# A change to a kernel

A Trainium2 kernel in Tile for eight cores. Each change is traced through the code before it is run; then its result is given, and at the end why.

## The inputs

From the reference program:

~~~python
D_MODEL = 2048
BATCH = 1
SEQ = 256
DEPTH = 2
N_MIXERS = 2
GLA_HEADS = 4
GLA_DK = D_MODEL // 2
GLA_DV = D_MODEL
GLA_DK_HEAD = GLA_DK // GLA_HEADS
GLA_DV_HEAD = GLA_DV // GLA_HEADS
GLA_RANK = 16
GLA_TAU = 16.0
GLA_CHUNK = 64
FOX_HEADS = 16
FOX_HEAD_DIM = D_MODEL // FOX_HEADS
FOX_Q_BLOCK = 128
D_FF = 5632
CONV_WIDTH = 3
NORM_EPS = 1e-6
MOD_SCALE = 0.1
kernel_name = "hybrid_gla_fox_convffn_adaln"
_drawn_inputs = setup_float32
def setup_float32(seed: int = 0) -> dict:
    key = jax.random.key(0)
    ks = jax.random.split(key, 24)
    n_gla = (DEPTH + 1) // 2
    n_fox = DEPTH // 2
    f32 = jnp.float32
    def w(k, shape, fan_in, scale=1.0):
        return (scale * fan_in ** -0.5) * jax.random.normal(k, shape, f32)
    def gain(k, shape):
        return 1.0 + 0.05 * jax.random.normal(k, shape, f32)
    gla_in = 2 * GLA_DK + 2 * GLA_DV + GLA_RANK
    fox_in = 4 * D_MODEL + FOX_HEADS
    return {
        "x": jax.random.normal(ks[0], (BATCH, SEQ, D_MODEL), f32),
        "c": jax.random.normal(ks[1], (BATCH, D_MODEL), f32),
        "w_mod": w(ks[2], (DEPTH, D_MODEL, 6 * D_MODEL), D_MODEL, MOD_SCALE),
        "b_mod": 0.02 * jax.random.normal(ks[3], (DEPTH, 6 * D_MODEL), f32),
        "norm_mix": gain(ks[4], (DEPTH, D_MODEL)),
        "norm_ffn": gain(ks[5], (DEPTH, D_MODEL)),
        "gla_w_in": w(ks[6], (n_gla, D_MODEL, gla_in), D_MODEL),
        "gla_w_gate": w(ks[7], (n_gla, GLA_RANK, GLA_DK), GLA_RANK),
        "gla_b_gate": 0.1 * jax.random.normal(ks[8], (n_gla, GLA_DK), f32),
        "gla_norm": gain(ks[9], (n_gla, GLA_DV)),
        "gla_w_out": w(ks[10], (n_gla, GLA_DV, D_MODEL), GLA_DV),
        "fox_w_in": w(ks[11], (n_fox, D_MODEL, fox_in), D_MODEL),
        "fox_b_f": 3.0 + 0.5 * jax.random.normal(ks[12], (n_fox, FOX_HEADS), f32),
        "fox_q_norm": gain(ks[13], (n_fox, FOX_HEAD_DIM)),
        "fox_k_norm": gain(ks[14], (n_fox, FOX_HEAD_DIM)),
        "fox_w_out": w(ks[15], (n_fox, D_MODEL, D_MODEL), D_MODEL),
        "ffn_w_up": w(ks[16], (DEPTH, D_MODEL, 2 * D_FF), D_MODEL),
        "ffn_conv_w": w(ks[17], (DEPTH, CONV_WIDTH, 2 * D_FF), CONV_WIDTH),
        "ffn_conv_b": 0.02 * jax.random.normal(ks[18], (DEPTH, 2 * D_FF), f32),
        "ffn_w_down": w(ks[19], (DEPTH, D_FF, D_MODEL), D_FF),
        "norm_final": gain(ks[20], (D_MODEL,)),
    }
def setup_float32(seed=0):
    import zlib
    import numpy as np
    out = dict(_drawn_inputs(seed))
    spreads = {}
    factors = {'fox_q_norm': 8.0, 'fox_k_norm': 8.0, 'ffn_conv_b': 3.043}
    for name, (base, spread) in spreads.items():
        noise = np.random.default_rng([zlib.crc32(name.encode()), seed]).standard_normal(out[name].shape)
        drawn = base * np.exp(spread * noise) if base else spread * noise
        out[name] = __import__('jax').numpy.asarray(drawn.astype(out[name].dtype))
    for name, factor in factors.items():
        out[name] = (out[name] * factor).astype(out[name].dtype)
    return out
def setup_inputs():
    return {k: jnp.asarray(v).astype(jnp.bfloat16) for k, v in setup_float32(0).items()}
~~~

## The kernel

This version passes the check below. Parts that the changes do not touch are left out, as marked.

~~~python
import numpy as np
import ml_dtypes
from concourse import mybir, bass
F32 = mybir.dt.float32
BF = mybir.dt.bfloat16
AF = mybir.ActivationFunctionType
OP = mybir.AluOpType
ALL8 = ("core_a", "core_b", "hbm")
HEAD4 = ("core_a", "core_b")
EPS = 1e-6
GROUPS = [list(range(8))]
T = 128
def input_shard_spec():
    return {
        "x": (None, None, ALL8),
        "norm_mix": (None, ALL8),
        "norm_ffn": (None, ALL8),
        "norm_final": (ALL8,),
        "gla_norm": (None, ALL8),
        "gla_w_gate": (None, None, HEAD4),
        "gla_b_gate": (None, HEAD4),
        "gla_w_out": (None, ALL8, None),
        "fox_w_out": (None, ALL8, None),
        "fox_b_f": (None, ALL8),
        "ffn_w_down": (None, ALL8, None),
    }
class PS:
    def __init__(self, tile, bank):
        self.tile, self.bank = tile, bank
    def __getitem__(self, k):
        return self.tile[k]
class Thread:
    def __init__(self, gen, prio):
        self.gen, self.prio, self.cond, self.fin = gen, prio, lambda: 0, 0.0
class Clocked:
    def __init__(self, k, eng, fixed, per):
        self._k, self._e, self._fixed, self._per, self.free, self._last = k, eng, fixed, per, 0.0, None
    def __getattr__(self, name):
        f = getattr(self._e, name)
        if name in ("dma_start", "partition_id", "preload_act_table_set"):
            return f
        def call(out, *a, **kw):
            n = int(np.prod(out.shape[1:]))
            th, k = self._k.cur, self._k
            dep = th.fin if k.last_eng is not self else 0.0
            start = max(self.free, k.t, dep)
            self.free = start + self._fixed + self._per * n + (150 if "scale" in kw and not isinstance(kw["scale"], float) else 0)
            th.fin = max(th.fin, self.free + 120)
            k.last_eng = self
            return f(out, *a, **kw)
        return call
class Proxy:
    def __init__(self, nc, vector, scalar):
        self._nc, self.vector, self.scalar = nc, vector, scalar
    def __getattr__(self, name):
        return getattr(self._nc, name)
class K:
    NB = 8
    WINDOW = 4
    NS = {"w4": 16, "up": 8, "dnr": 1, "wa": 1}
    def __init__(self, tc, ins, outs):
        nc = tc.nc
        self.cur, self.last_eng = Thread(None, 0), None
        self.dve, self.act_e = Clocked(self, nc.vector, 110, 1.04), Clocked(self, nc.scalar, 110, 0.83)
        self.tc, self.nc, self.ins, self.out = tc, Proxy(nc, self.dve, self.act_e), ins, outs[0]
        self.wd = []
        self.t = 0.0
        self.ev = {}
        self.free_banks = list(range(self.NB))
        self.pool_free = self.dma_free = 0.0
        self.W, self.slot, self.cnt = {}, {}, {}
        self.left, self.fins = {}, {}
    def drive(self, threads):
        while threads:
            best, nxt = None, None
            for th in threads:
                w = th.cond()
                if w is None:
                    continue
                if w <= self.t:
                    if best is None or th.prio < best.prio:
                        best = th
                elif nxt is None or w < nxt:
                    nxt = w
            if best is None:
                if nxt is None:
                    raise RuntimeError("no thread can run")
                self.t = nxt
                continue
            self.cur, self.last_eng = best, None
            try:
                r = next(best.gen)
            except StopIteration:
                threads.remove(best)
                continue
            best.cond = lambda: 0
            if not isinstance(r, tuple):
                self.t += r
                best.fin = self.t + 120
            elif r[0] == "lat":
                best.cond = lambda w=self.t + r[1]: w
            elif r[0] == "fin":
                best.cond = lambda w=best.fin: w
            elif r[0] == "spawn":
                th = Thread(r[1], r[2])
                th.fin = best.fin
                threads.append(th)
            elif r[0] == "until":
                best.cond = lambda w=r[1]: w
            elif r[0] == "ev":
                best.cond = lambda n=r[1]: self.ev.get(n)
            elif r[0] == "pr":
                best.prio = r[1]
            elif r[0] == "bank":
                best.cond = lambda n=r[1]: 0 if len(self.free_banks) >= n else None
    def set(self, name, lat=0):
        self.ev[name] = self.t + lat
    def set_fin(self, name):
        self.ev[name] = self.cur.fin
    def room(self, *engs):
        while max(e.free for e in engs) > self.t + 200:
            yield ("until", max(e.free for e in engs) - 200)
    def ps(self, shape, dtype, name, keep=0):
        yield ("bank", 1 + keep)
        b = self.free_banks.pop(0)
        t = self.pp.tile(shape, dtype, tag=f"ps{b}", name=name, bufs=1)
        t_ = PS(t, b)
        return t_
    def rel(self, *tiles):
        for t in tiles:
            self.free_banks.append(t.bank)
    def wload(self, out, in_):
        if out.shape[0] == 128 and len(out.shape) == 3 and out.shape[1] == 8:
            for j in (0, 4):
                self.wload1(out[:, j:j + 4], in_[:, j:j + 4])
        elif len(out.shape) == 2 and out.shape[1] == 2048:
            for j in (0, 1024):
                self.wload1(out[:, j:j + 1024], in_[:, j:j + 1024])
        else:
            self.wload1(out, in_)
    def wload1(self, out, in_):
        d = self.nc.sync.dma_start(out=out, in_=in_)
        if len(self.wd) >= self.WINDOW:
            self.tc.add_manual_dep(
                d.ins, self.wd[-self.WINDOW].ins.name,
                mybir.DependencyInfo(mybir.DependencyClass.Sync, mybir.DependencyReason.DATA),
                reason="stream window")
        self.wd.append(d)
        return d
    def loader(self):
        for key, tag, shape, src in self.loads():
            if tag is None:
                src()
                self.set("late", 3000)
                continue
            i = self.cnt.get(tag, 0)
            self.cnt[tag] = i + 1
            n = self.NS[tag]
            if i >= n:
                yield ("ev", f"free:{tag}:{i - n}")
            if tag == "dnr":
                t, dst = self.dnr, self.dnr[0:64, :]
            elif tag == "wa":
                t = self.wa
                dst = t[:, :, 0:16] if i == 0 else t[:, :, 0:2]
            else:
                t = self.wp.tile(shape, BF, tag=f"{tag}{i % n}", name=key, bufs=1)
                dst = t[:]
            if tag == "up":
                dst = t[:].rearrange("p k (g c) -> p k g c", g=2)
                for j in range(2):
                    self.wload(dst[:, j], src(j))
            else:
                self.wload(dst, src)
            self.W[key], self.slot[key] = t, f"free:{tag}:{i}"
            size = 2 * 128 * int(np.prod(shape[1:]))
            self.dma_free = max(self.dma_free, self.t + 1400) + size / 330
            self.ev["w:" + key] = self.dma_free + 1500
            yield ("lat", 0)
    def wfree(self, *keys):
        for k in keys:
            self.ev[self.slot[k]] = self.t
    def loads(self):
        ins, pid, hid = self.ins, self.pid, self.hid
        def mod(l, i):
            src = ins["w_mod"][l, :, bass.ds(pid * 256 + 2048 * i, 256)].rearrange("(p k) c -> p k c", k=16)
            for h in range(2):
                yield f"m{l}{i}{h}", "w4", [128, 8, 256], src[:, 8 * h:8 * h + 8, :]
        def cols(w, col, name):
            src = w[:, bass.ds(col, 256)].rearrange("(k p) c -> p k c", p=128)
            for h in range(2):
                yield f"{name}{h}", "w4", [128, 8, 256], src[:, 8 * h:8 * h + 8, :]
        def out(w, name):
            for k in range(2):
                yield f"{name}{k}", "w4", [128, 2048], w[128 * k:128 * k + 128, :]
        for l in range(2):
            yield from mod(l, 0)
            yield from mod(l, 1)
            if l == 0:
                yield None, None, None, self.late_loads
            if l == 0:
                wi = ins["gla_w_in"][0]
                yield "wa0", "wa", [128, 16, 16], wi[:, 6144:6160].rearrange("(k p) c -> p k c", p=128)
                base = [hid * 256, hid * 256 + 1024, pid * 256 + 2048, pid * 256 + 4096]
            else:
                wi = ins["fox_w_in"][0]
                yield "wa1", "wa", [128, 16, 2], wi[:, bass.ds(pid * 2 + 8192, 2)].rearrange("(k p) c -> p k c", p=128)
                base = [pid * 256 + 2048 * i for i in range(4)]
            for i in (3, 2, 0, 1):
                yield from cols(wi, base[i], f"i{l}{i}")
            yield from out(ins["gla_w_out" if l == 0 else "fox_w_out"][0], f"o{l}")
            yield from mod(l, 2)
            yield from mod(l, 3)
            yield from mod(l, 4)
            for c in range(8):
                yield f"u{l}{c}", "up", [128, 2, 1408], lambda j, c=c, l=l: ins["ffn_w_up"][l][
                    256 * c + 128 * j:256 * c + 128 * j + 128, :].rearrange("p (g c) -> p g c", g=2)[
                        :, :, bass.ds(pid * 704, 704)]
            wd = ins["ffn_w_down"][l]
            for k in range(5):
                yield f"d{l}{k}", "w4", [128, 2048], wd[128 * k:128 * k + 128, :]
            yield f"d{l}5", "dnr", [64, 2048], wd[640:704, :]
            yield from mod(l, 5)
    def setup(self, cp, pp):
        nc, ins = self.nc, self.ins
        pid = nc.sync.partition_id()
        self.pid = pid
# ... lines 228 to 238 left out
        cb = cp.tile([128, 640], BF, name="cb")
        q.dma_start(out=cb[:], in_=nc.inline_tensor(cst, name="cst_bf")[:, :])
        ct = cp.tile([128, 16], BF, name="ct")
        q.dma_start(out=ct[:], in_=ins["c"][0, :].rearrange("(p k) -> p k", p=128))
        xt = self.apool.tile([128, 2, 256], BF, tag="Sb00", name="xt", bufs=1)
        q.dma_start(out=xt[:], in_=ins["x"][0].rearrange("(h p) d -> p h d", p=128))
        R = 14
        rows = cp.tile([R, 256], BF, name="rows")
# ... lines 247 to 254 left out
        tbl = nc.inline_tensor(tb, name="cst_sel")
# ... lines 256 to 258 left out
        self.onesb = cp.tile([128, 128], BF, name="onesb")
        nc.vector.memset(self.onesb[:], 1.0)
        self.onesf = cp.tile([128, 128], F32, name="onesf")
        nc.vector.memset(self.onesf[:], 1.0)
        self.epst = cp.tile([128, 1], F32, name="epst")
        nc.vector.memset(self.epst[:], EPS)
        e = cp.tile([128, 16], F32, name="ce")
        nc.scalar.activation(e[:], ct[:], AF.Exp, scale=-1.0)
        self.cond = cp.tile([128, 16], BF, name="cond")
        self.sig_tail(e[:])
        self.xs = [cp.tile([128, 2, T], F32, name=f"xs{i}") for i in range(2)]
        for h in range(2):
            pt = pp.tile([128, 2, T], BF, tag=f"ps{h}", name="ptx", bufs=1)
# ... lines 272 to 275 left out
        cols = cp.tile([128, 2, R], F32, name="cols")
        pt = pp.tile([128, 2, R], BF, tag="ps2", name="ptc", bufs=1)
# ... lines 278 to 281 left out
        cols1 = cp.tile([128, 2, R], F32, name="cols1")
        nc.vector.tensor_scalar(cols1[:], cols[:], 1.0, None, OP.add)
        self.cols1 = cols1
        late = cp.tile([8, 256], BF, name="late")
        nc.vector.memset(late[:], 0.0)
        def late_loads():
            q = nc.sync
            selc = cp.tile([128, 1], F32, name="selc")
            q.dma_start(out=selc[:], in_=tbl[bass.ds(pid, 1), :].rearrange("o p -> p o"))
            q.dma_start(out=self.wg[0:16, :], in_=ins["gla_w_gate"][0])
            q.dma_start(out=late[0:1, :], in_=ins["gla_b_gate"][:, :])
            q.dma_start(out=late[1:2, :], in_=ins["gla_norm"][:, :])
            q.dma_start(out=late[2:4, :], in_=ins["norm_ffn"][:, :])
            q.dma_start(out=late[4:5, :], in_=ins["norm_final"][:].rearrange("(o d) -> o d", o=1))
            q.dma_start(out=late[5:6, 0:128], in_=ins["fox_q_norm"][:, :])
            q.dma_start(out=late[6:7, 0:128], in_=ins["fox_k_norm"][:, :])
            q.dma_start(out=late[7:8, 0:2], in_=ins["fox_b_f"][:, :])
            crow = []
            for l in range(2):
                cr = self.apool.tile([4, 1408], BF, tag=f"ysend{l}", name=f"cr{l}", bufs=1)
                q.dma_start(out=cr[0:3, :].rearrange("w (g c) -> w g c", g=2),
                            in_=ins["ffn_conv_w"][l].rearrange("w (g c) -> w g c", g=2)[:, :, bass.ds(pid * 704, 704)])
                q.dma_start(out=cr[3:4, :].rearrange("w (g c) -> w g c", g=2),
                            in_=ins["ffn_conv_b"][l:l + 1].rearrange("w (g c) -> w g c", g=2)[:, :, bass.ds(pid * 704, 704)])
                crow.append(cr)
            self.late = selc, late, crow
        self.late_loads = late_loads
        self.srow = [cp.tile([128, T], F32, name=f"srow{i}") for i in range(2)]
        for r_ in self.srow:
            nc.gpsimd.memset(r_[:], 0.0)
        self.nsr = 0
        self.wa = cp.tile([128, 16, 128], BF, name="wa")
        nc.gpsimd.memset(self.wa[:], 0.0)
        self.wg = cp.tile([128, 256], BF, name="wg")
        nc.gpsimd.memset(self.wg[:], 0.0)
        self.act = [cp.tile([128, 6, T], BF, name=f"act{i}") for i in range(2)]
        for a in self.act:
            nc.gpsimd.memset(a[:, 5, :], 0.0)
        self.dnr = cp.tile([128, 2048], BF, name="dnr")
        nc.gpsimd.memset(self.dnr[:], 0.0)
        self.ncum = [cp.tile([128, 256], BF, name=f"ncum{i}") for i in range(2)]
        for a in self.ncum:
            nc.gpsimd.memset(a[:], 0.0)
    def late_setup(self):
        nc, cp = self.nc, self.cp
        yield ("ev", "late")
        selc, late, crow = self.late
        self.scanm = cp.tile([128, 256], F32, name="scanm")
# ... lines 330 to 332 left out
        self.self_ = cp.tile([128, 128], F32, name="self_")
        nc.vector.tensor_scalar(self.self_[:], self.onesf[:], selc[:, 0:1], None, OP.mult)
        cols = cp.tile([128, 2, 8], F32, name="cols_late")
# ... lines 336 to 341 left out
        qg = cp.tile([128, 1], F32, name="qg")
# ... lines 343 to 346 left out
        for l in range(2):
            cm = cp.tile([4, 2, 64], BF, name=f"cm{l}")
# ... lines 349 to 353 left out
            w = cp.tile([128, 11, 4], F32, name=f"cw{l}")
# ... lines 355 to 359 left out
    def blkcols(ap, blk):
        if blk < 5:
            return ap[:, 128 * blk:128 * blk + 128]
        if blk < 10:
            o = 704 + 128 * (blk - 5)
            return ap[:, o:o + 128]
        return None
    def sig_tail(self, e):
        self.nc.scalar.activation(e, e, AF.Ln, bias=1.0)
        self.nc.scalar.activation(e, e, AF.Exp, scale=-1.0)
    @staticmethod
    def mixed(ap):
        return ap.rearrange("p (g c) -> p g c", g=2)[:, :, 640:704]
    def coll(self, dst, src, size, **kw):
        with self.tc.collective(replica_groups=GROUPS, shared_outs=[dst], sems=1) as cc:
            (recv,) = cc.sems
            inc = cc.remote_dma_broadcast_einops(dst, src, remote_sem=recv, **kw)
            cc.wait_inc(recv, inc, acquire=[dst])
        t = max(self.t, self.pool_free + 750) + 400
        t = t + max(0, min(self.dma_free - t, 2800)) + size
        self.dma_free = max(self.dma_free, self.t) + size
        self.pool_free = t + 450
        self.cur.fin = self.pool_free
        return ("until", self.pool_free)
    def mods(self):
        nc = self.nc
        for l in range(2):
            for i, kind in enumerate(("sh", "scm", "g", "sh", "scf", "g")):
                p = None
                keys = [f"m{l}{i}{h}" for h in range(2)]
                if (l, i) == (0, 2):
                    yield ("ev", "late2")
                yield ("ev", "w:" + keys[1])
                p = yield from self.ps([128, 2], F32, "pmod", 1)
                for b in range(2):
                    for k in range(16):
                        nc.tensor.matmul(p[:, b:b + 1], self.W[keys[k // 8]][:, k % 8, 128 * b:128 * b + 128],
                                         self.cond[:, k:k + 1], start=k == 0, stop=k == 15)
                yield 950
                self.wfree(*keys)
                r = self.cp.tile([128, 2], F32, name=f"mod{l}{i}")
                base = (self.cols0 if kind == "sh" else self.cols1)[:, :, 2 + 6 * l + i]
                nc.vector.tensor_tensor(r[:], p[:], base, OP.add)
                if kind.startswith("sc"):
                    gain = self.cols0[:, :, l] if kind == "scm" else self.cols[:, :, 2 + l]
                    r2 = self.cp.tile([128, 2], F32, name=f"modg{l}{i}")
                    nc.vector.tensor_tensor(r2[:], r[:], gain, OP.mult)
                    r = r2
                self.rel(p)
                self.mod[l, i] = r
                self.set_fin(f"mod{l}{i}")
    def rstd(self, X, sq, selm, n):
        nc, ap = self.nc, self.apool
        ps = yield from self.ps([128, T], F32, "pssq")
# ... lines 414 to 417 left out
        row = ap.tile([1, T], F32, tag=f"row{X}", name="row", bufs=1)
        nc.vector.tensor_copy(row[:], ps[0:1, :])
        self.rel(ps)
        dst = self.srow[X]
        yield ("fin",)
        yield self.coll(dst[0:8, :], row[:], 50, repeat="R p f -> S (R p) f")
        pb = yield from self.ps([128, T], F32, "pbc")
        nc.tensor.matmul(pb[:], selm[:], dst[:], start=True, stop=True)
        yield 350
        yield ("fin",)
        rs = ap.tile([128, T], F32, tag=f"rs{X}", name="rs", bufs=1)
        nc.scalar.activation(rs[:], pb[:], AF.Ln, scale=1.0 / n, bias=self.epst[:, 0:1])
        nc.scalar.activation(rs[:], rs[:], AF.Exp, scale=-0.5)
        self.rel(pb)
        yield ("fin",)
        return rs
    def norm(self, X):
        nc, ap = self.nc, self.apool
        xs = self.xs[X]
        sq = ap.tile([128, 2, T], BF, tag=f"sq{X}", name="sq", bufs=1)
        nc.vector.tensor_tensor(sq[:], xs[:], xs[:], OP.mult)
        yield ("fin",)
        rs = yield from self.rstd(X, sq, self.onesf, 2048)
        xn = ap.tile([128, 2, T], F32, tag=f"xn{X}", name="xn", bufs=1)
        nc.vector.tensor_tensor(xn[:], xs[:], rs[:].unsqueeze(1).to_broadcast([128, 2, T]), OP.mult)
        return xn
    def norm_ag(self, X, l, i):
        nc, ap = self.nc, self.apool
        xn = yield from self.norm(X)
        yield ("fin",)
        yield ("ev", f"mod{l}{i}")
        yield ("ev", f"mod{l}{i + 1}")
        sh, G = self.mod[l, i], self.mod[l, i + 1]
        if X == 1:
            yield ("ev", f"pay{l}{i}")
        pay = ap.tile([128, 2, T + 2], BF, tag=f"pay{X}", name="pay", bufs=1)
        for b in range(2):
            nc.vector.tensor_scalar(pay[:, b, 2:], xn[:, b, :], G[:, b:b + 1], sh[:, b:b + 1], OP.mult, OP.add)
        if X == 0:
            nc.vector.memset(pay[:, :, 0:2], 0.0)
            self.lastpay = pay
            self.set(f"pay{l}{i}")
        else:
            nc.vector.tensor_copy(pay[:, :, 0:2], self.lastpay[:, :, T:T + 2])
        h = self.hp.tile([128, 8, 2, T + 2], BF, tag=f"h{X}", name="h", bufs=1)
        yield ("fin",)
        yield self.coll(h[:].rearrange("p s b t -> p s (b t)"), pay[:].rearrange("p b t -> p (b t)"), 1500,
                        repeat="R p f -> S p R f")
        return h
    def rs_update(self, X, ysend, l, i):
        nc, ap = self.nc, self.apool
        recv = ap.tile([128, 8, 2 * T], BF, tag=f"recv{X}", name="recv", bufs=1)
        yield self.coll(recv[:], ysend[:].rearrange("p (s b) t -> p s (b t)", s=8), 1500, rearrange="R p S f -> S p R f")
        yield ("ev", f"mod{l}{i}")
        gm = self.mod[l, i]
        ps = yield from self.ps([128, 2, T], F32, "psum_y")
        for s in range(8):
            nc.tensor.matmul(ps[:].rearrange("p b t -> p (b t)"), self.ident, recv[:, s, :], start=s == 0, stop=s == 7)
        yield 1100
        yield ("fin",)
        for b in range(2):
            nc.vector.scalar_tensor_tensor(self.xs[X][:, b, :], ps[:, b, :], gm[:, b:b + 1], self.xs[X][:, b, :],
                                           OP.mult, OP.add)
        self.rel(ps)
        yield ("fin",)
    def proj_out(self, X, lhs, rhs, nk, wkeys):
        nc = self.nc
        ys = self.apool.tile([128, 16, T], BF, tag=f"ysend{X}", name="ysend", bufs=1)
        yield ("pr", 2)
        for k in wkeys:
            yield ("ev", "w:" + k)
        for g in range(4):
            ps = yield from self.ps([128, 4, T], F32, "pout", 1)
            for j in range(4):
                m = 4 * g + j
                for k in range(nk):
                    nc.tensor.matmul(ps[:, j, :], lhs(k, m), rhs(k), start=k == 0, stop=k == nk - 1)
            yield 4 * nk * 68
            if g % 2:
                nc.scalar.copy(ys[:, 4 * g:4 * g + 4, :], ps[:])
            else:
                nc.vector.tensor_copy(ys[:, 4 * g:4 * g + 4, :], ps[:])
            self.rel(ps)
        if X == 1:
            self.wfree(*wkeys)
        yield ("pr", 1)
        yield ("fin",)
        return ys
    def inproj(self, X, l, h):
        nc = self.nc
        yield ("pr", 10 + 4 * l + X)
        mv = lambda k: h[:, k // 2, k % 2, 2:]
        w = lambda i, k: self.W[f"i{l}{i}{k // 8}"][:, k % 8, :]
        done = lambda i: self.wfree(f"i{l}{i}0", f"i{l}{i}1") if X == 1 else None
        pa = yield from self.ps([128, T], F32, "pa", 2)
        yield ("ev", f"w:wa{l}")
        for k in range(16):
            nc.tensor.matmul(pa[:], self.W[f"wa{l}"][:, k, :], mv(k), start=k == 0, stop=k == 15)
        yield 1090
        if X == 1:
            self.wfree(f"wa{l}")
        self.set(f"pa{l}{X}", 100)
        yield ("ev", f"w:i{l}31")
        pra = yield from self.ps([128, 2, T], F32, "pra", 2)
        for b in range(2):
            for k in range(16):
                nc.tensor.matmul(pra[:, b, :], w(3, k)[:, 128 * b:128 * b + 128], mv(k), start=k == 0, stop=k == 15)
            yield 1090
        done(3)
        yield ("ev", f"w:i{l}21")
        pv = yield from self.ps([128, 256], F32, "pv", 2)
# ... lines 529 to 533 left out
        if l == 0:
            v = self.apool.tile([128, 256], BF, tag=f"v{X}", name="v", bufs=1)
# ... lines 536 to 551 left out
    def gla(self, X, l, h):
        nc, ap = self.nc, self.apool
        yield ("ev", "late2")
        pqk, pra, pa, v = yield from self.inproj(X, l, h)
        if X == 1:
            yield ("ev", f"mix{l}0")
        aT = ap.tile([128, T], BF, tag="aT", name="aT", bufs=1)
        nc.scalar.copy(aT[:], pa[:])
        self.rel(pa)
        f2 = lambda n: ap.tile([128, 2, T], F32, tag="f" + n, name=n, bufs=1)
# ... lines 562 to 591 left out
        dec = ap.tile([128, 4, 1], F32, tag="dec", name="dec", bufs=1)
        nc.scalar.activation(dec[:], c4[:, :, 63:64], AF.Exp, scale=1.0 / 16)
        b2 = lambda n: ap.tile([128, 2, T], BF, tag="b" + n, name=n, bufs=1)
# ... lines 595 to 609 left out
        am = ap.tile([128, T], BF, tag="am", name="am", bufs=1)
        kT = ap.tile([128, 256], BF, tag="kT", name="kT", bufs=1)
# ... lines 612 to 618 left out
        for n in range(2):
# ... lines 620 to 626 left out
            S = ap.tile([128, 2, 256], F32, tag=f"S{n}", name="S", bufs=1)
# ... lines 628 to 635 left out
            sb = ap.tile([128, 2, 256], BF, tag=f"Sb{X}{n}", name="Sb", bufs=1)
# ... lines 637 to 650 left out
        sq = ap.tile([128, 2, T], BF, tag=f"sq{X}", name="sqo", bufs=1)
# ... lines 652 to 664 left out
    def fox(self, X, l, h):
        nc, ap = self.nc, self.apool
        yield ("ev", "late2")
        pqk, pra, pa, v = yield from self.inproj(X, l, h)
# ... lines 669 to 671 left out
        b4 = lambda n: ap.tile([128, 4, T], BF, tag=share[n], name=n, bufs=1)
        f4 = lambda n: ap.tile([128, 4, T], F32, tag=share[n], name=n, bufs=1)
        f1 = lambda n: ap.tile([2, T], F32, tag="f" + n, name=n, bufs=1)
# ... lines 675 to 714 left out
        S = T * (X + 1)
# ... lines 716 to 726 left out
        er = ap.tile([128, 2, T], F32, tag="fer", name="eg", bufs=1)
        nc.scalar.activation(er[:], pra[:, 0:2, :], AF.Exp, scale=-1.0)
        self.rel(pra)
        nm = ap.tile([128, 2], F32, tag="nm", name="nm", bufs=1)
        nc.vector.tensor_reduce(nm[:], pl[:, :, 0:S], mybir.AxisListType.X, OP.max, negate=True)
        yield ("fin",)
        p = ap.tile([128, 2, 256], F32, tag="S0", name="p", bufs=1)
        sm = ap.tile([128, 2], F32, tag="sm", name="sm", bufs=1)
# ... lines 735 to 738 left out
        rc = ap.tile([128, 2], F32, tag="rc", name="rc", bufs=1)
        nc.vector.reciprocal(rc[:], sm[:])
        pn = ap.tile([128, 2, 256], BF, tag="feb", name="pn", bufs=1)
# ... lines 742 to 751 left out
        pT = ap.tile([128, 2, 2, T], BF, tag="fenb", name="pT", bufs=1)
# ... lines 753 to 762 left out
        og = ap.tile([128, 2, T], BF, tag=f"bog{X}", name="ogf", bufs=1)
        nc.vector.tensor_tensor(og[:], po[:], er[:], OP.mult)
        self.rel(po)
        self.set(f"mix{l}{X}")
        yield ("fin",)
        wo = lambda k, m: self.W[f"o{l}{k}"][:, 128 * m:128 * m + 128]
        return (yield from self.proj_out(X, wo, lambda k: og[:, k, :], 2, [f"o{l}0", f"o{l}1"]))
    def conv(self, X, l, g, blks, ps, G, V, E):
        nc, ap, cw, act = self.nc, self.apool, self.cw[l], self.act[X]
        def sig(bl, pa=slice(0, 128)):
            nc.scalar.activation(E[pa, bl, :], G[pa, bl, :], AF.Exp, scale=-1.0)
            self.sig_tail(E[pa, bl, :])
        def mul(bl, pa=slice(0, 128)):
            nc.vector.tensor_tensor(V[pa, bl, :], V[pa, bl, :], G[pa, bl, :], OP.mult)
            nc.vector.tensor_tensor(act[pa, bl, :], V[pa, bl, :], E[pa, bl, :], OP.mult)
        if g:
            yield ("ev", f"conv{l}{X}{g - 1}")
        u = ap.tile([128, 3, T + 2], F32, tag="u", name="u", bufs=2)
        nc.scalar.copy(u[:, 0:len(blks)], ps[:, 0:len(blks)])
        ts = []
        for j, blk in enumerate(blks):
            t = ap.tile([128, T], F32, tag="t", name="t", bufs=3)
            nc.scalar.activation(t[:], ps[:, j, 2:], AF.Identity, scale=cw[:, blk, 2:3], bias=cw[:, blk, 3:4])
            ts.append(t)
        self.rel(ps)
        for j, blk in enumerate(blks):
            c = lambda i: cw[:, blk, i:i + 1]
            t = ts[j]
            yield from self.room(self.dve)
            nc.vector.scalar_tensor_tensor(t[:], u[:, j, 1:T + 1], c(1), t[:], OP.mult, OP.add)
            if blk < 10:
                dst = G[:, blk, :] if blk < 5 else V[:, blk - 5, :]
                nc.vector.scalar_tensor_tensor(dst, u[:, j, 0:T], c(0), t[:], OP.mult, OP.add)
            else:
                nc.vector.scalar_tensor_tensor(G[0:64, 5, :], u[0:64, j, 0:T], cw[0:64, blk, 0:1], t[0:64, :],
                                               OP.mult, OP.add)
                nc.vector.scalar_tensor_tensor(V[0:64, 5, :], u[64:128, j, 0:T], cw[64:128, blk, 0:1],
                                               t[64:128, :], OP.mult, OP.add)
        self.set(f"conv{l}{X}{g}")
        yield ("fin",)
        lo = slice(0, 64)
        if g == 0:
            sig(slice(0, 2))
            yield ("ev", f"conv{l}{X}1")
            yield ("fin",)
            mul(slice(0, 2))
        elif g == 1:
            sig(slice(2, 3))
            yield ("fin",)
            mul(slice(2, 3))
        elif g == 2:
            sig(slice(3, 5))
            yield ("ev", f"conv{l}{X}3")
            yield ("fin",)
            mul(slice(3, 5))
        else:
            sig(slice(5, 6), lo)
            yield ("fin",)
            mul(slice(5, 6), lo)
        left = self.left[l, X] = self.left.get((l, X), 4) - 1
        self.fins[l, X] = max(self.fins.get((l, X), 0), self.cur.fin)
        if not left:
            self.ev[f"act{l}{X}"] = self.fins[l, X]
    def ffn(self, X, l, h):
        nc, ap = self.nc, self.apool
        cw = self.cw[l]
        yield ("pr", 12 + 4 * l + X)
        if X == 1:
            yield ("ev", f"act{l}0")
        G = ap.tile([128, 6, T], F32, tag="G", name="G", bufs=1)
        V = ap.tile([128, 6, T], BF, tag="V", name="V", bufs=1)
        E = ap.tile([128, 6, T], F32, tag="E", name="E", bufs=1)
        act = self.act[X]
        order = [0, 5, 1, 6, 2, 7, 3, 8, 4, 10, 9]
        up = lambda k: self.W[f"u{l}{k // 2}"][:, k % 2, :]
        for g in range(4):
            blks = order[3 * g:3 * g + 3]
            ps = yield from self.ps([128, 3, T + 2], F32, "pup", 2)
            for j, blk in enumerate(blks):
                for k in range(16):
                    if g == 0 and j == 0 and k % 2 == 0:
                        if k and k % 4 == 0:
                            yield 280
                        yield ("ev", f"w:u{l}{k // 2}")
                    lhs = self.blkcols(up(k), blk) if blk < 10 else self.um[:, k, :]
                    nc.tensor.matmul(ps[:, j, :], lhs, h[:, k // 2, k % 2, :], start=k == 0, stop=k == 15)
                yield 1110 if (g, j) != (0, 0) else 280
            if g == 0 and X == 0:
                for c in range(8):
                    yield from self.room(self.dve)
                    nc.vector.tensor_copy(self.um[:, 2 * c:2 * c + 2, :].rearrange("p k (g c) -> p k g c", g=2),
                                          self.W[f"u{l}{c}"][:].rearrange("p k (g c) -> p k g c", g=2)[:, :, :, 640:704])
            if g == 3 and X == 1:
                self.wfree(*[f"u{l}{c}" for c in range(8)])
            yield ("spawn", self.conv(X, l, g, blks, ps, G, V, E), 3 + 0.1 * g)
        yield ("pr", 2)
        yield ("ev", f"act{l}{X}")
        dn = [f"d{l}{k}" for k in range(6)]
        return (yield from self.proj_out(X, lambda k, m: self.W[dn[k]][:, 128 * m:128 * m + 128],
                                         lambda k: act[:, k, :], 6, dn))
    def final(self, X):
        nc, ap = self.nc, self.apool
        xn = yield from self.norm(X)
        y = ap.tile([128, 2, T], BF, tag=f"sq{X}", name="yf", bufs=1)
# ... lines 867 to 873 left out
        yt = ap.tile([128, 256], BF, tag=f"v{X}", name="yt", bufs=1)
        nc.vector.tensor_copy(yt[:], pt[:])
        self.rel(pt)
        o = ap.tile([128, 8, 256], BF, tag=f"recv{X}", name="of", bufs=1)
        yield ("fin",)
        yield self.coll(o[:], yt[:], 1500, repeat="R p f -> S p R f")
        nc.sync.dma_start(out=self.out[0, T * X:T * X + T, :], in_=o[:].rearrange("p s f -> p (s f)"))
    def half(self, X):
        yield ("pr", 1)
        h = yield from self.norm_ag(X, 0, 0)
        for l in range(2):
            ys = yield from (self.gla if l == 0 else self.fox)(X, l, h)
            yield from self.rs_update(X, ys, l, 2)
            h = yield from self.norm_ag(X, l, 3)
            ys = yield from self.ffn(X, l, h)
            yield from self.rs_update(X, ys, l, 5)
            if l == 0:
                h = yield from self.norm_ag(X, 1, 0)
        yield from self.final(X)
    def run(self):
        tc, nc, ins = self.tc, self.nc, self.ins
        with tc.sbuf_pool(name="cp", bufs=1) as cp, tc.sbuf_pool(name="wp", bufs=1) as wp, \
                tc.sbuf_pool(name="hp", bufs=1) as hp, tc.sbuf_pool(name="ap", bufs=1) as apool, \
                tc.psum_pool(name="pp", bufs=1) as pp, tc.manual_schedule():
            self.cp, self.wp, self.hp, self.apool, self.pp = cp, wp, hp, apool, pp
            self.mod = {}
            self.setup(cp, pp)
            self.kx = [cp.tile([128, 2, 256], BF, name=f"kx{i}") for i in range(2)]
            self.vx = [cp.tile([128, 256], BF, name=f"vx{i}") for i in range(2)]
            self.um = cp.tile([128, 16, 128], BF, name="um")
            self.drive([Thread(self.loader(), 0), Thread(self.late_setup(), 1.2), Thread(self.half(0), 1), Thread(self.half(1), 1),
                        Thread(self.mods(), 1.5)])
def kernel(tc, ins, outs):
    K(tc, ins, outs).run()
~~~

## The check

Each version is built for the chip and then run in the instruction-level simulator with its race detector on. The run must end, and the outputs must be finite and agree with the reference within bounds. A version can fail by a data race, a semaphore race, a deadlock, NaN or inf, wrong values, a read of memory that it has not written, or a refusal by the build. The simulator fills memory that was never written with NaN and refuses most reads of bytes that still belong to an earlier tile. Tile gives a tile its slot at its first write; tiles of one tag take their slots in the order in which the code first writes them, while other ready work may be reordered; a deadlock over slots is found when the kernel is built. The race detector takes semaphore waits and drains, with what follows from them, as order. Queue order serves between TensorE's matmuls and transposes, except in the row-tile case below; on another engine it does not order a compute instruction's write after an earlier compute instruction's read, whatever the distance. It also counts as data races, when nothing orders them, two engines on one PSUM bank and 32-partition quadrant, reads included; two matmuls from different row tiles of one tiling mode into one bank and quadrant; and two Pool instructions in which different Q7 cores both read or both write the same 16 partitions, the cores being counted from each operand's start partition. A wait on an engine's compute instruction covers its earlier compute instructions. Most reads of SBUF or PSUM bytes last written under another tensor's name are refused, padding included.

## Change 1, to the kernel above

~~~diff
--- before.py
+++ after.py
@@ -24,6 +24,8 @@
         "fox_b_f": (None, ALL8),
         "ffn_w_down": (None, ALL8, None),
     }
+KINDS = "th" + "t" + "rth" * 2 + "rth" + "rt" + "r"
+ORDER = "010101010101010101010101010101"
 class PS:
     def __init__(self, tile, bank):
         self.tile, self.bank = tile, bank
@@ -56,8 +58,8 @@
         return getattr(self._nc, name)
 class K:
     NB = 8
-    WINDOW = 4
-    NS = {"w4": 16, "up": 8, "dnr": 1, "wa": 1}
+    WINDOW = 3
+    NS = {"w4": 15, "up": 8, "dnr": 1, "wa": 1}
     def __init__(self, tc, ins, outs):
         nc = tc.nc
         self.cur, self.last_eng = Thread(None, 0), None
@@ -67,9 +69,9 @@
         self.t = 0.0
         self.ev = {}
         self.free_banks = list(range(self.NB))
-        self.pool_free = self.dma_free = 0.0
+        self.pool_free, self.dma_free = 0.0, 2400.0
         self.W, self.slot, self.cnt = {}, {}, {}
-        self.left, self.fins = {}, {}
+        self.left, self.fins, self.used = {}, {}, {}
     def drive(self, threads):
         while threads:
             best, nxt = None, None
@@ -149,10 +151,6 @@
         return d
     def loader(self):
         for key, tag, shape, src in self.loads():
-            if tag is None:
-                src()
-                self.set("late", 3000)
-                continue
             i = self.cnt.get(tag, 0)
             self.cnt[tag] = i + 1
             n = self.NS[tag]
@@ -176,10 +174,17 @@
             size = 2 * 128 * int(np.prod(shape[1:]))
             self.dma_free = max(self.dma_free, self.t + 1400) + size / 330
             self.ev["w:" + key] = self.dma_free + 1500
+            for _ in range(2):
+                if self.late_fns and key[0] in "io":
+                    self.late_fns.pop(0)()
+                    if not self.late_fns:
+                        self.ev["late"] = self.dma_free + 2000
             yield ("lat", 0)
-    def wfree(self, *keys):
+    def wfree(self, *keys, users=2):
         for k in keys:
-            self.ev[self.slot[k]] = self.t
+            n = self.used[k] = self.used.get(k, 0) + 1
+            if n == users:
+                self.ev[self.slot[k]] = self.t
     def loads(self):
         ins, pid, hid = self.ins, self.pid, self.hid
         def mod(l, i):
@@ -196,8 +201,6 @@
         for l in range(2):
             yield from mod(l, 0)
             yield from mod(l, 1)
-            if l == 0:
-                yield None, None, None, self.late_loads
             if l == 0:
                 wi = ins["gla_w_in"][0]
                 yield "wa0", "wa", [128, 16, 16], wi[:, 6144:6160].rearrange("(k p) c -> p k c", p=128)
@@ -284,28 +287,31 @@
         self.cols1 = cols1
         late = cp.tile([8, 256], BF, name="late")
         nc.vector.memset(late[:], 0.0)
-        def late_loads():
-            q = nc.sync
-            selc = cp.tile([128, 1], F32, name="selc")
-            q.dma_start(out=selc[:], in_=tbl[bass.ds(pid, 1), :].rearrange("o p -> p o"))
-            q.dma_start(out=self.wg[0:16, :], in_=ins["gla_w_gate"][0])
-            q.dma_start(out=late[0:1, :], in_=ins["gla_b_gate"][:, :])
-            q.dma_start(out=late[1:2, :], in_=ins["gla_norm"][:, :])
-            q.dma_start(out=late[2:4, :], in_=ins["norm_ffn"][:, :])
-            q.dma_start(out=late[4:5, :], in_=ins["norm_final"][:].rearrange("(o d) -> o d", o=1))
-            q.dma_start(out=late[5:6, 0:128], in_=ins["fox_q_norm"][:, :])
-            q.dma_start(out=late[6:7, 0:128], in_=ins["fox_k_norm"][:, :])
-            q.dma_start(out=late[7:8, 0:2], in_=ins["fox_b_f"][:, :])
-            crow = []
-            for l in range(2):
-                cr = self.apool.tile([4, 1408], BF, tag=f"ysend{l}", name=f"cr{l}", bufs=1)
-                q.dma_start(out=cr[0:3, :].rearrange("w (g c) -> w g c", g=2),
-                            in_=ins["ffn_conv_w"][l].rearrange("w (g c) -> w g c", g=2)[:, :, bass.ds(pid * 704, 704)])
-                q.dma_start(out=cr[3:4, :].rearrange("w (g c) -> w g c", g=2),
-                            in_=ins["ffn_conv_b"][l:l + 1].rearrange("w (g c) -> w g c", g=2)[:, :, bass.ds(pid * 704, 704)])
-                crow.append(cr)
-            self.late = selc, late, crow
-        self.late_loads = late_loads
+        q = nc.sync
+        selc = cp.tile([128, 1], F32, name="selc")
+        d = lambda o, i: lambda: q.dma_start(out=o, in_=i)
+        fns = [
+            d(late[0:1, :], ins["gla_b_gate"][:, :]),
+            d(late[1:2, :], ins["gla_norm"][:, :]),
+            lambda: q.dma_start(out=self.wg[0:16, :], in_=ins["gla_w_gate"][0]),
+            lambda: q.dma_start(out=selc[:], in_=tbl[bass.ds(pid, 1), :].rearrange("o p -> p o")),
+            d(late[2:4, :], ins["norm_ffn"][:, :]),
+            d(late[4:5, :], ins["norm_final"][:].rearrange("(o d) -> o d", o=1)),
+            d(late[5:6, 0:128], ins["fox_q_norm"][:, :]),
+            d(late[6:7, 0:128], ins["fox_k_norm"][:, :]),
+            d(late[7:8, 0:2], ins["fox_b_f"][:, :]),
+        ]
+        crow = []
+        for l in range(2):
+            cr = self.apool.tile([4, 1408], BF, tag=f"ysend{l}", name=f"cr{l}", bufs=1)
+            fns.append(lambda cr=cr, l=l: q.dma_start(
+                out=cr[0:3, :].rearrange("w (g c) -> w g c", g=2),
+                in_=ins["ffn_conv_w"][l].rearrange("w (g c) -> w g c", g=2)[:, :, bass.ds(pid * 704, 704)]))
+            fns.append(lambda cr=cr, l=l: q.dma_start(
+                out=cr[3:4, :].rearrange("w (g c) -> w g c", g=2),
+                in_=ins["ffn_conv_b"][l:l + 1].rearrange("w (g c) -> w g c", g=2)[:, :, bass.ds(pid * 704, 704)]))
+            crow.append(cr)
+        self.late, self.late_fns = (selc, late, crow), fns
         self.srow = [cp.tile([128, T], F32, name=f"srow{i}") for i in range(2)]
         for r_ in self.srow:
             nc.gpsimd.memset(r_[:], 0.0)
@@ -370,17 +376,33 @@
     @staticmethod
     def mixed(ap):
         return ap.rearrange("p (g c) -> p g c", g=2)[:, :, 640:704]
-    def coll(self, dst, src, size, **kw):
-        with self.tc.collective(replica_groups=GROUPS, shared_outs=[dst], sems=1) as cc:
-            (recv,) = cc.sems
-            inc = cc.remote_dma_broadcast_einops(dst, src, remote_sem=recv, **kw)
-            cc.wait_inc(recv, inc, acquire=[dst])
+    def open_next(self):
+        if self.nopen == len(ORDER):
+            return
+        X = int(ORDER[self.nopen])
+        kind = self.kinds[X].pop(0)
+        self.nopen += 1
+        dst = {"t": self.srow[X][0:8, :], "r": self.recv[X][:], "h": self.h[X][:].rearrange("p s b t -> p s (b t)")}[kind]
+        cm = self.tc.collective(replica_groups=GROUPS, shared_outs=[dst], sems=1)
+        self.opened = X, kind, dst, cm, cm.__enter__()
+    def coll(self, X, kind, src, **kw):
+        while self.opened[0] != X:
+            yield ("ev", f"coll{self.nopen}")
+        _, k, dst, cm, cc = self.opened
+        assert k == kind, (k, kind)
+        (recv,) = cc.sems
+        inc = cc.remote_dma_broadcast_einops(dst, src, remote_sem=recv, **kw)
+        cc.wait_inc(recv, inc, acquire=[dst])
+        cm.__exit__(None, None, None)
+        size = 50 if kind == "t" else 1500
         t = max(self.t, self.pool_free + 750) + 400
-        t = t + max(0, min(self.dma_free - t, 2800)) + size
+        t = t + max(0, min(self.dma_free - t, 2000)) + size
         self.dma_free = max(self.dma_free, self.t) + size
         self.pool_free = t + 450
         self.cur.fin = self.pool_free
-        return ("until", self.pool_free)
+        self.set(f"coll{self.nopen}")
+        self.open_next()
+        yield ("until", self.cur.fin)
     def mods(self):
         nc = self.nc
         for l in range(2):
@@ -396,7 +418,7 @@
                         nc.tensor.matmul(p[:, b:b + 1], self.W[keys[k // 8]][:, k % 8, 128 * b:128 * b + 128],
                                          self.cond[:, k:k + 1], start=k == 0, stop=k == 15)
                 yield 950
-                self.wfree(*keys)
+                self.wfree(*keys, users=1)
                 r = self.cp.tile([128, 2], F32, name=f"mod{l}{i}")
                 base = (self.cols0 if kind == "sh" else self.cols1)[:, :, 2 + 6 * l + i]
                 nc.vector.tensor_tensor(r[:], p[:], base, OP.add)
@@ -420,7 +442,7 @@
         self.rel(ps)
         dst = self.srow[X]
         yield ("fin",)
-        yield self.coll(dst[0:8, :], row[:], 50, repeat="R p f -> S (R p) f")
+        yield from self.coll(X, "t", row[:], repeat="R p f -> S (R p) f")
         pb = yield from self.ps([128, T], F32, "pbc")
         nc.tensor.matmul(pb[:], selm[:], dst[:], start=True, stop=True)
         yield 350
@@ -459,15 +481,13 @@
             self.set(f"pay{l}{i}")
         else:
             nc.vector.tensor_copy(pay[:, :, 0:2], self.lastpay[:, :, T:T + 2])
-        h = self.hp.tile([128, 8, 2, T + 2], BF, tag=f"h{X}", name="h", bufs=1)
-        yield ("fin",)
-        yield self.coll(h[:].rearrange("p s b t -> p s (b t)"), pay[:].rearrange("p b t -> p (b t)"), 1500,
-                        repeat="R p f -> S p R f")
-        return h
+        yield ("fin",)
+        yield from self.coll(X, "h", pay[:].rearrange("p b t -> p (b t)"), repeat="R p f -> S p R f")
+        return self.h[X]
     def rs_update(self, X, ysend, l, i):
         nc, ap = self.nc, self.apool
-        recv = ap.tile([128, 8, 2 * T], BF, tag=f"recv{X}", name="recv", bufs=1)
-        yield self.coll(recv[:], ysend[:].rearrange("p (s b) t -> p s (b t)", s=8), 1500, rearrange="R p S f -> S p R f")
+        recv = self.recv[X]
+        yield from self.coll(X, "r", ysend[:].rearrange("p (s b) t -> p s (b t)", s=8), rearrange="R p S f -> S p R f")
         yield ("ev", f"mod{l}{i}")
         gm = self.mod[l, i]
         ps = yield from self.ps([128, 2, T], F32, "psum_y")
@@ -498,8 +518,7 @@
             else:
                 nc.vector.tensor_copy(ys[:, 4 * g:4 * g + 4, :], ps[:])
             self.rel(ps)
-        if X == 1:
-            self.wfree(*wkeys)
+        self.wfree(*wkeys)
         yield ("pr", 1)
         yield ("fin",)
         return ys
@@ -508,14 +527,13 @@
         yield ("pr", 10 + 4 * l + X)
         mv = lambda k: h[:, k // 2, k % 2, 2:]
         w = lambda i, k: self.W[f"i{l}{i}{k // 8}"][:, k % 8, :]
-        done = lambda i: self.wfree(f"i{l}{i}0", f"i{l}{i}1") if X == 1 else None
+        done = lambda i: self.wfree(f"i{l}{i}0", f"i{l}{i}1")
         pa = yield from self.ps([128, T], F32, "pa", 2)
         yield ("ev", f"w:wa{l}")
         for k in range(16):
             nc.tensor.matmul(pa[:], self.W[f"wa{l}"][:, k, :], mv(k), start=k == 0, stop=k == 15)
         yield 1090
-        if X == 1:
-            self.wfree(f"wa{l}")
+        self.wfree(f"wa{l}")
         self.set(f"pa{l}{X}", 100)
         yield ("ev", f"w:i{l}31")
         pra = yield from self.ps([128, 2, T], F32, "pra", 2)
@@ -767,14 +785,18 @@
         yield ("fin",)
         wo = lambda k, m: self.W[f"o{l}{k}"][:, 128 * m:128 * m + 128]
         return (yield from self.proj_out(X, wo, lambda k: og[:, k, :], 2, [f"o{l}0", f"o{l}1"]))
-    def conv(self, X, l, g, blks, ps, G, V, E):
+    def conv(self, X, l, g, blks, ps, G, V):
         nc, ap, cw, act = self.nc, self.apool, self.cw[l], self.act[X]
-        def sig(bl, pa=slice(0, 128)):
-            nc.scalar.activation(E[pa, bl, :], G[pa, bl, :], AF.Exp, scale=-1.0)
-            self.sig_tail(E[pa, bl, :])
-        def mul(bl, pa=slice(0, 128)):
-            nc.vector.tensor_tensor(V[pa, bl, :], V[pa, bl, :], G[pa, bl, :], OP.mult)
-            nc.vector.tensor_tensor(act[pa, bl, :], V[pa, bl, :], E[pa, bl, :], OP.mult)
+        def silu(b0, b1, pa=slice(0, 128)):
+            g_ = G[pa, b0:b1, :]
+            E = ap.tile([128, 3, T], F32, tag="E", name="E", bufs=2)
+            e = E[pa, 0:b1 - b0, :]
+            nc.scalar.activation(e, g_, AF.Exp, scale=-1.0)
+            self.sig_tail(e)
+            yield ("fin",)
+            nc.vector.tensor_tensor(g_, g_, e, OP.mult)
+        def mul(b0, b1, pa=slice(0, 128)):
+            nc.vector.tensor_tensor(act[pa, b0:b1, :], V[pa, b0:b1, :], G[pa, b0:b1, :], OP.mult)
         if g:
             yield ("ev", f"conv{l}{X}{g - 1}")
         u = ap.tile([128, 3, T + 2], F32, tag="u", name="u", bufs=2)
@@ -802,23 +824,15 @@
         yield ("fin",)
         lo = slice(0, 64)
         if g == 0:
-            sig(slice(0, 2))
-            yield ("ev", f"conv{l}{X}1")
-            yield ("fin",)
-            mul(slice(0, 2))
+            yield from silu(0, 3)
         elif g == 1:
-            sig(slice(2, 3))
-            yield ("fin",)
-            mul(slice(2, 3))
+            yield from silu(3, 5)
         elif g == 2:
-            sig(slice(3, 5))
-            yield ("ev", f"conv{l}{X}3")
-            yield ("fin",)
-            mul(slice(3, 5))
+            yield from silu(5, 6, lo)
+            mul(5, 6, lo)
+            mul(0, 3)
         else:
-            sig(slice(5, 6), lo)
-            yield ("fin",)
-            mul(slice(5, 6), lo)
+            mul(3, 5)
         left = self.left[l, X] = self.left.get((l, X), 4) - 1
         self.fins[l, X] = max(self.fins.get((l, X), 0), self.cur.fin)
         if not left:
@@ -827,13 +841,10 @@
         nc, ap = self.nc, self.apool
         cw = self.cw[l]
         yield ("pr", 12 + 4 * l + X)
-        if X == 1:
-            yield ("ev", f"act{l}0")
-        G = ap.tile([128, 6, T], F32, tag="G", name="G", bufs=1)
-        V = ap.tile([128, 6, T], BF, tag="V", name="V", bufs=1)
-        E = ap.tile([128, 6, T], F32, tag="E", name="E", bufs=1)
+        G = ap.tile([128, 6, T], BF, tag=f"G{X}", name="G", bufs=1)
+        V = ap.tile([128, 6, T], BF, tag=f"V{X}", name="V", bufs=1)
         act = self.act[X]
-        order = [0, 5, 1, 6, 2, 7, 3, 8, 4, 10, 9]
+        order = [0, 1, 2, 3, 4, 5, 10, 6, 7, 8, 9]
         up = lambda k: self.W[f"u{l}{k // 2}"][:, k % 2, :]
         for g in range(4):
             blks = order[3 * g:3 * g + 3]
@@ -847,14 +858,17 @@
                     lhs = self.blkcols(up(k), blk) if blk < 10 else self.um[:, k, :]
                     nc.tensor.matmul(ps[:, j, :], lhs, h[:, k // 2, k % 2, :], start=k == 0, stop=k == 15)
                 yield 1110 if (g, j) != (0, 0) else 280
-            if g == 0 and X == 0:
+            if g == 1 and X == 1:
+                yield ("ev", f"um{l}")
+            if g == 1 and X == 0:
+                self.set(f"um{l}")
                 for c in range(8):
                     yield from self.room(self.dve)
                     nc.vector.tensor_copy(self.um[:, 2 * c:2 * c + 2, :].rearrange("p k (g c) -> p k g c", g=2),
                                           self.W[f"u{l}{c}"][:].rearrange("p k (g c) -> p k g c", g=2)[:, :, :, 640:704])
-            if g == 3 and X == 1:
+            if g == 3:
                 self.wfree(*[f"u{l}{c}" for c in range(8)])
-            yield ("spawn", self.conv(X, l, g, blks, ps, G, V, E), 3 + 0.1 * g)
+            yield ("spawn", self.conv(X, l, g, blks, ps, G, V), 3 + 0.1 * g)
         yield ("pr", 2)
         yield ("ev", f"act{l}{X}")
         dn = [f"d{l}{k}" for k in range(6)]
@@ -874,12 +888,13 @@
         yt = ap.tile([128, 256], BF, tag=f"v{X}", name="yt", bufs=1)
         nc.vector.tensor_copy(yt[:], pt[:])
         self.rel(pt)
-        o = ap.tile([128, 8, 256], BF, tag=f"recv{X}", name="of", bufs=1)
-        yield ("fin",)
-        yield self.coll(o[:], yt[:], 1500, repeat="R p f -> S p R f")
+        o = self.recv[X]
+        yield ("fin",)
+        yield from self.coll(X, "r", yt[:], repeat="R p f -> S p R f")
         nc.sync.dma_start(out=self.out[0, T * X:T * X + T, :], in_=o[:].rearrange("p s f -> p (s f)"))
     def half(self, X):
         yield ("pr", 1)
+        yield ("until", 4200)
         h = yield from self.norm_ag(X, 0, 0)
         for l in range(2):
             ys = yield from (self.gla if l == 0 else self.fox)(X, l, h)
@@ -898,6 +913,10 @@
             self.cp, self.wp, self.hp, self.apool, self.pp = cp, wp, hp, apool, pp
             self.mod = {}
             self.setup(cp, pp)
+            self.recv = [apool.tile([128, 8, 2 * T], BF, name=f"recv{X}") for X in range(2)]
+            self.h = [hp.tile([128, 8, 2, T + 2], BF, name=f"h{X}") for X in range(2)]
+            self.kinds, self.nopen = [list(KINDS), list(KINDS)], 0
+            self.open_next()
             self.kx = [cp.tile([128, 2, 256], BF, name=f"kx{i}") for i in range(2)]
             self.vx = [cp.tile([128, 256], BF, name=f"vx{i}") for i in range(2)]
             self.um = cp.tile([128, 16, 128], BF, name="um")
~~~

### Trace

1. The hunks in order.
 - `KINDS`, `ORDER`: fixed order for 30 collectives.
 - `WINDOW` 4→3 and `NS["w4"]` 16→15: stream window, weight slots.
 - `dma_free` start, `used`: clock model and counters.
 - `loader`: late DMAs interleaved with the weights whose keys begin with `i` or `o`.
 - `wfree`: frees a slot after two users (`users=1` in `mods`).
 - `late_loads` becomes `late_fns`; `selc`, `cr` tiles are made in `setup`.
 - `open_next`/`coll`: each collective is entered one ahead, on persistent `srow`, `recv`, `h`.
 - `rstd`, `norm_ag`, `rs_update`, `final`: new calls to it.
 - `proj_out`, `inproj`: both halves call `wfree`.
 - `conv`: tag `E` becomes [128,3,T] with 2 buffers; SiLU is written into `G`.
 - `ffn`: the `act{l}0` gate is removed; `G{X}`, `V{X}` in BF; new `order`; `um` copies move to g=1 under event `um{l}`.
 - `half`: starts at 4200. `run`: allocates `recv`, `h` and opens the first collective.

2. Do the kinds agree with the calls? `KINDS` expands to t h t r t h r t h r t h r t r, 15 letters. The calls of one half are norm_ag (t,h), the GLA norm (t), r, norm_ag (t,h), r, norm_ag (t,h), r after fox, norm_ag (t,h), r, then final (t,r). That is 15, provided the partly left-out `gla` calls `rstd` once and `fox` never does. `ORDER` has 30 digits, so the counts agree.

3. Can an early-entered collective let peers overwrite bytes still to be read? Entry i of half X is opened only after X's entry i−1 has been issued. No two neighbouring letters are equal, so the previous entry of the same kind is i−2 or older. `srow` is read by `matmul(pb[:], selm[:], dst[:])` before X's next call; `recv` by the `self.ident` matmuls before the following t; `h` in `inproj` or `ffn` before the following t or r. All old reads are therefore traced before the entry. This closes as far as the printed code goes.

4. Can the fixed order hang the threads? A waiting half yields `coll{self.nopen}`; `coll` sets that name before `open_next` raises `nopen`. The first trip sets `coll1` and opens half 1; the last finds `nopen == 30` and returns. X=1 needs `pay{l}{i}`, set by X=0 before its h, and `mix{l}0`. In fox that is set before `proj_out`; for gla the line is left out.

5. Weight slots: with 15 w4 slots, load 19 (`m041`) waits for load 4 (`i030`), freed after both halves' `done(3)`. Nothing before that point needs `m04`. The `u` slots are freed by both halves at g=3, after the `um` copies in g=1. Each key reaches its user count. No cycle shows here.

6. The late DMAs write `wg`, `late`, `selc` and `cr` under their own names. There are 13 functions, two per `i` or `o` key, so the seventh such key sets `late`. `late_setup` waits for that event. This closes.

7. `conv` with the new block order: g=0 fills G0..G2, g=1 fills G3, G4 and V0, g=2 takes mixed block 10 into G5/V5 and blocks 6, 7 into V1, V2, and g=3 fills V3, V4. `mul(0,3)` comes at g=2 after V0..V2, `mul(3,5)` at g=3. Rows 64–127 of block 5 stay at the memset zero in `act`. Indices agree.

8. Can convs of the two halves collide over `t` (3 buffers) and `u` (2), now that `act{l}0` is gone? A conv traces three `t` writes (two at g=3) before yielding in `room`. A second conv's `t` writes then need releases that the first conv's later vector operations give. If the second conv overtakes on the vector queue (a smaller g has the better priority), its own operation could stand in front of the release it needs. That is a possible deadlock; it depends on arrivals and is kept as a lesser suspicion.

9. Who writes `um` before half 1 reads it? Half 0 at g=1 runs `self.set(f"um{l}")` first, and only afterwards the eight-trip loop, each trip starting with `yield from self.room(self.dve)`. Half 1 waits `("ev", f"um{l}")` at the end of its g=1, and in g=2 traces block 10 with `self.um[:, k, :]`. The event thus means "copies started". Does anything else hold half 1 back?

10. Half 0 has priority 12, half 1 has 13. With weights present, half 0 spends about 4·280 + 5·1110 = 6670 ns on g=0 and g=1. Half 1's h follows on the Pool model 750+400+1500+450 = 3100 ns later, at most 2000 more. So half 1 is ready at the start of g=0 when half 0 reaches the copies.

11. A copy of 256 elements costs 110+1.04·256 ≈ 376 on the clock, above the 200 margin, so trips 1..7 each yield for about 176. In each gap half 1 takes a turn: four of 280 for block 0, then two of 1110 for blocks 1 and 2. That uses the gaps after c=0..5. After c=6 half 1 spawns its g=0 conv at priority 3.

12. That conv puts about 1.5 µs on the scalar clock, and its vector operations start after `th.fin`, so `dve.free` jumps to about t+2.1 µs. `room` before c=7 must wait. Half 1 traces blocks 3 and 4. The conv's next two blocks each push `dve.free` by about 486, again above the margin, and the conv outranks half 0, so block 5 goes through too. Half 1 then meets `um{l}`, already set, spawns the next conv (another push), and traces block 10. The copy c=7 is not yet traced.

13. Consequence for l=0: matmuls k=14,15 read `um[:, 14:16, :]` with no earlier write. `um` is allocated in `run`, and its only printed writer is this loop. Dependencies follow the traced order, so the read cannot wait for a copy traced later. The estimate uses a few hundred ns of margin; half 0's own g=0 conv work on the vector clock makes the gaps more, not fewer. For l=1 the same slip would use layer 0's columns.

14. Space: `h` and `recv` existed before under tags; `G`, `V` become BF pairs and `E` two half-size buffers, 2·1536·2+3072 = 9216 bytes against 3072+1536+3072 = 7680. Growth is small and one w4 slot (4096 bytes) is given up.

15. Weighing: the early-opened collectives close by step 3. The strongest fault is the event set ahead of the copies it stands for, which by steps 10–12 lets half 1 read the tail of `um` before any write in layer 0. The `t` deadlock is possible but less determined. The forecast is a read of never-written memory.

Verdict before the run: it reads memory that it has not written, or goes out of bounds (chance of passing: 24 in 100).

### Result

The version read memory that it had not written, or went out of bounds.

~~~text
concourse.bass_interp.WorkerFailure: Worker process crashed during simulation: 1 (exit code 1), 2 (exit code 1), 3 (exit code 1), 4 (exit code 1), 5 (exit code 1), 6 (exit code 1), 7 (exit code 1), 8 (exit code 1)
Worker 1 raised RuntimeError: Attempt to read data for sbuf tensor um_188 (id: 40) accessed memory that's uninitialized
(The other workers' errors are in this exception's `raised`, and on stderr.)
~~~

## Trying a fix

Steps 9 to 13 found this fault. The message's `um_188` (id 40) is their `um`; the uninitialized read fits half 1's block 10 matmuls on columns whose copy was untraced. `um{l}` must follow all eight copies; the printed `pay` and `conv` events already follow their writes.

~~~diff
--- before.py
+++ after.py
@@ -862,9 +862,9 @@
                 yield ("ev", f"um{l}")
             if g == 1 and X == 0:
-                self.set(f"um{l}")
                 for c in range(8):
                     yield from self.room(self.dve)
                     nc.vector.tensor_copy(self.um[:, 2 * c:2 * c + 2, :].rearrange("p k (g c) -> p k g c", g=2),
                                           self.W[f"u{l}{c}"][:].rearrange("p k (g c) -> p k g c", g=2)[:, :, :, 640:704])
+                self.set(f"um{l}")
             if g == 3:
                 self.wfree(*[f"u{l}{c}" for c in range(8)])
~~~

Half 1 can trace block 10 only after all eight copies, so its matmuls depend on them in both layers. The copy loop waits only on the vector clock and needs no bank, so the threads cannot hang here. No space is added. The later start of half 1's g=1 conv changes the interleaving over `t`, `u` and `E`, where a slot deadlock remains possible; a fault hidden behind the early stop is the other risk. Chance of passing: 74 in 100.

The patched version passed the check.

The run confirms that with `self.set(f"um{l}")` after the loop no uninitialized read of `um` is left and no second fault was hidden behind it; the patched version was not run on a chip. The patch cures the fault. It gives up only half 1 passing its wait while copies are still being traced. The run does not show which columns were missing before, nor that other interleavings over `t`, `u` and `E` would be safe.

## Why change 1 failed

These events order only the Python tracing. Tile builds its dependencies from the access history in traced order, so a read traced before its write gets no wait for it. Before the change, `if X == 1: yield ("ev", f"act{l}0")` held half 1 until half 0's activations were traced, with the copies made at `g == 0`.

A chip would be harmed too (not run): the matmuls would use whatever SBUF held, or in layer 1 possibly layer 0's columns.

The trace in hindsight. Steps 9 to 13 decided it, with `room` as the place where half 1 can slip in.

Step 3 holds: no two neighbouring letters of `KINDS` are equal, so the previous entry of the same kind is i−2 or older, and half X's next `coll` call follows the reads of that entry's buffer.

Steps 10 to 12 estimate the clock, since the arrival times are not fixed by the printed lines alone; the result confirms an early read, not that exactly c=7 was missing. Step 11 is wrong that trips 1..7 each yield for about 176: `drive` sets `last_eng` to `None` at every resume, so `call` also starts a copy no earlier than `th.fin`, which lies 120 after the end of the copy before. After a short turn of half 1 the gap is therefore longer and can hold more than one turn, so half 1 can reach its conv earlier than step 11 counts. Step 12's push of about 486 leaves out the same 120 where a block resumes before `th.fin`. Both slips leave the conclusion standing.

Steps 2 and 4 rest in part on left-out `gla` and `fox` lines. The `t` deadlock doubted in step 8 did not arise: the patched version keeps those lines and passes, which settles it for that version's traced order.

To carry over. When a gate between two interleaved tracing threads is replaced by an event, check that the event is set after the last write it stands for is traced, above all where the writing loop yields.
